# A change to a kernel

A Trainium2 kernel in raw Bass. Each change is traced through the code before it is run; then its result is given, and at the end why.

## The inputs

From the reference program:

~~~python
D_MODEL = 2048
BATCH = 1
SEQ = 512
DEPTH = 1
MIX_W = D_MODEL
ATT_W = MIX_W // 2
HEAD_DIM = 128
N_ATT_HEADS = ATT_W // HEAD_DIM
CONV_W = MIX_W // 4
CONV_TAPS = 3
POOL_W = MIX_W - ATT_W - CONV_W
POOL_WINDOWS = (2, 4, 8, 16)
POOL_GROUP = POOL_W // len(POOL_WINDOWS)
Q_BLOCK = 128
LN_EPS = 1e-5
DEEPNORM_ALPHA = (2 * DEPTH) ** 0.25
DEEPNORM_BETA = (8 * DEPTH) ** -0.25
IN_WIDTHS = (ATT_W, ATT_W, ATT_W, ATT_W, N_ATT_HEADS,
             CONV_W, CONV_W, CONV_W, CONV_W, POOL_W, POOL_W)
IN_W = sum(IN_WIDTHS)
IN_SPLITS = tuple(sum(IN_WIDTHS[:i + 1]) for i in range(len(IN_WIDTHS) - 1))
CHUNK = 64
D_MIX = D_MODEL
ATTN_WIDTH = D_MIX // 2
SSD_WIDTH = D_MIX - ATTN_WIDTH
ATTN_HEAD_DIM = 128
ATTN_Q_HEADS = ATTN_WIDTH // ATTN_HEAD_DIM
ATTN_KV_HEADS = 2
ROPE_THETA = 500000.0
ROPE_PARTIAL_DIV = 4
IDX_HEADS = 16
IDX_HEAD_DIM = 64
IDX_TOPK_MAX = 256
SSD_HEAD_DIM = 64
SSD_HEADS = SSD_WIDTH // SSD_HEAD_DIM
SSD_GROUPS = 4
SSD_STATE = 128
SSD_CONV = 4
def setup_inputs(seed=0):
    out = dict(first_inputs(seed))
    for name, value in second_inputs(seed + 1).items():
        if name != "x":
            out[name + "_2"] = value
    return out
def setup_inputs(seed=0):
    import zlib
    import numpy as np
    out = dict(_drawn_inputs(seed))
    spreads = {}
    factors = {'pool_scale': 4.027, 'conv_b_2': 8.0, 'd_skip_2': 2.692, 'ln_b_2': 5.569}
    for name, (base, spread) in spreads.items():
        noise = np.random.default_rng([zlib.crc32(name.encode()), seed]).standard_normal(out[name].shape)
        drawn = base * np.exp(spread * noise) if base else spread * noise
        out[name] = __import__('jax').numpy.asarray(drawn.astype(out[name].dtype))
    for name, factor in factors.items():
        out[name] = (out[name] * factor).astype(out[name].dtype)
    return out
~~~

## The kernel

This version passes the check below. Parts that the changes do not touch are left out, as marked.

~~~python
from contextlib import ExitStack, contextmanager
import concourse.bass as bass
from concourse import mybir
import numpy as np
P = 128
S = 512
D = 2048
QB = S // P
KT = D // P
UNIT = 1024
UK = UNIT // P
HEADS = 8
# ... lines 13 to 27 left out
T_SSD = T_MISC + 1
# ... lines 29 to 48 left out
class Steps:
    def __init__(self, eng, sem):
        self.eng, self.sem, self.n, self.off = eng, sem, 0, 0
    def __call__(self, ins):
        ins.then_inc(self.sem, 1)
# ... lines 54 to 56 left out
    def loop(self, start, end, per):
        n0 = self.n
        with self.eng.Fori(start, end) as i:
            self.off = (i - start) * per
            yield i
            assert self.n - n0 == per, (self.n - n0, per)
        self.off = 0
        self.n = n0 + per * (end - start)
# ... lines 65 to 70 left out
def block_kernel(nc, x_t, x_rows, w_fg, stream, params, pool_w, ln1, ln2, rope_idx, rope_qk, out):
    fp32, fp32r = mybir.dt.float32, mybir.dt.float32r
    ACT, ALU, AX = mybir.ActivationFunctionType, mybir.AluOpType, mybir.AxisListType.X
    MULT, ADD, SUB, MIN, MAX = ALU.mult, ALU.add, ALU.subtract, ALU.min, ALU.max
    h_rows = nc.dram_tensor("h_rows", [S, D], fp32, kind="Internal").ap()
    decay_dram = nc.dram_tensor("decay_dram", [2 * SSD_HEADS, S], fp32, kind="Internal").ap()
    cum_dram = nc.dram_tensor("cum_dram", [HEADS, S], fp32, kind="Internal").ap()
    with ExitStack() as ctx:
        def sb(name, shape, dt=fp32):
            return ctx.enter_context(nc.sbuf_tensor(name, shape, dt))
        def sem(name):
# ... lines 82 to 87 stand in the diff
        w_hi = sb("w_hi", [P, 4, UNIT], fp32r)
        w_lo = sb("w_lo", [P, 4, UNIT], fp32r)
        kT_at = nc.sbuf_base
        kT = sb("kT", [P, 2, S])
        vN_at = nc.sbuf_base
        vN = sb("vN", [P, 2, QB, P])
        qT_at = nc.sbuf_base
        qT = sb("qT", [P, S])
        vT = sb("vT", [P, S])
        gT = sb("gT", [P, S])
        gate = sb("gate", [P, S])
        tmp = sb("tmp", [P, S])
# ... lines 100 to 105 stand in the diff
        ident = sb("ident", [P, P])
        upper = sb("upper", [P, P])
        last_row = sb("last_row", [P, P])
        ones = sb("ones", [P, P])
        par = sb("par", [P, NPAR])
        cumT = sb("cumT", [SSD_HEADS, S])
        cumN = sb("cumN", [P, QB, 16])
        dtN = sb("dtN", [P, QB, 16])
        wN = sb("wN", [P, QB, 16])
        ecumN = sb("ecumN", [P, QB, 16])
        widxN = sb("widxN", [P, QB, 16])
        chunk_decay = sb("chunk_decay", [P, QB, 16])
        nmax = sb("nmax", [P, QB])
        rowsum = sb("rowsum", [P, QB])
        rinv = sb("rinv", [P, QB])
        stats = sb("stats", [P, QB, 4, 6])
        mv = sb("mv", [P, QB, 2])
        rstd = sb("rstd", [P, QB, 2])
        top8 = sb("top8", [P, QB, 8])
        ea = sb("ea", [SSD_HEADS, 1])
        table_of = sb("table_of", [P, 1])
        late_hi = [nc.alloc_sbuf_tensor_at("late_hi0", [P, UNIT], fp32r, offset=kT_at),
# ... lines 128 to 133 stand in the diff
        gamma = probsT[:, :, :].rearrange("p a b -> p (a b)")
        beta = wide[:, :]
        gamma1 = [kT[:, 0, :], kT[:, 1, :], rope_q[:, 0, :], rope_q[:, 1, :]]
        beta1 = [vN[:, 0, :, :].rearrange("p j n -> p (j n)"), vN[:, 1, :, :].rearrange("p j n -> p (j n)"), qT, vT]
        xdt = wide[:, 0:1024].rearrange("p (c f) -> p c f", c=QB)
        states = wide[:, 1024:2048].rearrange("p (c f) -> p c f", c=QB)
        resid = [bias, probs]
        fg_raw = vN[:, 0, 0, :].rearrange("p (k c) -> p k c", k=KT)
        fg_w = w_hi[:, 0:2, :].rearrange("p s (k c) -> p (s k) c", c=P)
        def end_slot(blk, v):
            return (v + 2 * (T_BACK1 + 12, T_BACK2 + 12)[blk]) % 4
# ... lines 145 to 154 left out
        k_idx = vN[:, 1, :, :].rearrange("p j n -> p (j n)")
        blank = probs[:, 3, 0:P]
        XBC = [probs, feats]
        Z = [[probsT[:, 0, :], probsT[:, 1, :]], [feats[:, 4, :], feats[:, 5, :]]]
        LB = [rope_q[:, 0, :], rope_q[:, 1, :], vN[:, 0, :, :].rearrange("p j n -> p (j n)"), gate[:, :]]
        EB = [probsT[:, 3, :], qT[:, :], kT[:, 0, :], kT[:, 1, :]]
        SQ = [tmp[:, :], probsT[:, 2, :]]
        QI = [probs[:, 0, :], probs[:, 1, :], probs[:, 2, :], probs[:, 3, :], probsT[:, 0, :], probsT[:, 1, :],
              feats[:, 0, :], feats[:, 1, :]]
        RELU = [[vT, qT, gate], [bias[:, 0, :], vN[:, 0, :, :].rearrange("p j n -> p (j n)"), probsT[:, 3, :]]]
        banks = [ctx.enter_context(nc.psum_tensor(f"bank{i}", [P, S], fp32)) for i in range(8)]
        ACC, B, O, M = banks[0:2], banks[2:6], banks[6], banks[7]
        SETS = [B, [ACC[1], ACC[0], O, M]]
        BACK_SETS = [SETS, SETS[::-1]]
        TURNED = [B, [ACC[1], ACC[0], B[0], B[1]], [B[2], B[3], O, B[0]], [M, B[1], B[2], B[3]]]
        SCORES = [[B[1], B[2], B[3]], [B[0], O, M]]
# ... lines 171 to 173 left out
        def scores_of(t, i, half):
            return [B[3], O][half] if t <= NARROW else SCORES[half][i - 1]
# ... lines 176 to 180 left out
        first_hi, first_ready = sem("first_hi"), sem("first_ready")
        half_loaded, warm_set = sem("half_loaded"), sem("warm_set")
        par_loaded, poolw_loaded = sem("par_loaded"), sem("poolw_loaded")
        rope_i_loaded, rope_q_loaded = sem("rope_i_loaded"), sem("rope_q_loaded")
        consts, waits_passed = sem("consts"), sem("waits_passed")
        plane_hi, planes_ready = sem("plane_hi"), sem("planes_ready")
        act_steps, dve_steps, pool_steps = sem("act_steps"), sem("dve_steps"), sem("pool_steps")
        fg_turn = sem("fg_turn")
        cum_ready, cum_turned = sem("cum_ready"), sem("cum_turned")
        cum_stored, cum_loaded = sem("cum_stored"), sem("cum_loaded")
        scores_done, logits_ready = sem("scores_done"), sem("logits_ready")
# ... lines 192 to 197 stand in the diff
        ln_loaded, rows_taken = sem("ln_loaded"), sem("rows_taken")
        var_ready, root_ready, rstd_ready = sem("var_ready"), sem("root_ready"), sem("rstd_ready")
        rows_scaled = sem("rows_scaled")
        rest_normed, rows_summed = sem("rest_normed"), sem("rows_summed")
        rows_turned, rows_stored = sem("rows_turned"), sem("rows_stored")
        rest_scaled, act_scaled, bank_scaled = sem("rest_scaled"), sem("act_scaled"), sem("bank_scaled")
        ln1_loaded = [sem(f"ln1_loaded{db}") for db in range(4)]
        decay_kept, decay_loaded = sem("decay_kept"), [sem(f"decay_loaded{r}") for r in range(4)]
        prep_turn, prep_turned = sem("prep_turn"), sem("prep_turned")
        prep_ready, decay_spread = sem("prep_ready"), sem("decay_spread")
# ... lines 208 to 282 left out
        def _(pool):
# ... lines 284 to 305 left out
            def rope_k(g):
                k, sines = kT[:, g, :], (vT, gT)[g][:, :]
# ... lines 308 to 312 left out
            def end_low_parts(blk):
                for v in LAST_ORDER:
                    s = end_slot(blk, v)
                    pool.wait_ge(hi_ready, end_value(blk, v))
                    if v >= 6:
                        ins = nc.gpsimd.tensor_sub(late_lo[blk][v - 6][:, :], raw[:, s, :], late_hi[v - 6][:, :].bitcast(fp32))
                    else:
                        ins = nc.gpsimd.tensor_sub(w_lo[:, s, :], raw[:, s, :], w_hi[:, s, :].bitcast(fp32))
                    ins.then_inc(lo_ready, 1)
# ... lines 322 to 337 left out
        def _(pe):
            def mm(o, a, b, start=True, stop=True):
                return nc.tensor.matmul(o, a, b, start=start, stop=stop)
# ... lines 341 to 343 left out
            def project_first():
                pe.wait_ge(first_ready, 2)
                for e in range(KT):
# ... lines 347 to 350 left out
                    hi, lo = w_hi[:, 2 + u, P * k:P * k + P], w_lo[:, 2 + u, P * k:P * k + P]
                    mm(M[:, :], fg_w[:, e, :], planes_hi[:, e, :], e == 0, False)
                    fg_last = mm(M[:, :], fg_w[:, e, :], planes_lo[:, e, :], False, e == KT - 1)
                    if k == UK - 1:
                        fg_last.then_inc(unit_used, 1)
                    mm(ACC[1][:, :], hi, planes_hi[:, e, :], e == 0, False)
                    mm(ACC[1][:, :], hi, planes_lo[:, e, :], False, False)
                    last = mm(ACC[1][:, :], lo, planes_hi[:, e, :], False, e == KT - 1)
                last.then_inc(unit_used, 2)
            def project(tile, acc_before, planes_cut=None, after={}):
# ... lines 361 to 363 left out
                for u in range(2):
                    s = 2 * p + u
                    pe.wait_ge(lo_ready, 4 * m + s - 3)
                    for k in range(UK):
# ... lines 368 to 370 left out
                        hi, lo = w_hi[:, s, P * k:P * k + P], w_lo[:, s, P * k:P * k + P]
                        mm(ACC[p][:, :], hi, planes_hi[:, e, :], e == 0, False)
                        mm(ACC[p][:, :], hi, planes_lo[:, e, :], False, False)
                        last = mm(ACC[p][:, :], lo, planes_hi[:, e, :], False, e == KT - 1)
# ... lines 375 to 378 left out
            def project_half(tile, half, acc_before=None, after_unit={}):
# ... lines 380 to 382 left out
                tokens = slice(256 * half, 256 * half + 256)
                for u in range(2):
# ... lines 385 to 387 left out
                    for k in range(UK):
# ... lines 389 to 391 left out
                        hi, lo = w_hi[:, s, P * k:P * k + P], w_lo[:, s, P * k:P * k + P]
                        mm(ACC[p][:, tokens], hi, planes_hi[:, e, tokens], e == 0, False)
                        mm(ACC[p][:, tokens], hi, planes_lo[:, e, tokens], False, False)
                        last = mm(ACC[p][:, tokens], lo, planes_hi[:, e, tokens], False, e == KT - 1)
# ... lines 396 to 399 left out
            def head_scores(g):
                for i in range(QB):
                    n = P * (i + 1)
                    mm(B[i][:, 0:n], qT[:, P * i:n], kT[:, g, 0:n]).then_inc(scores_done, 1)
            def head_turn(a):
                for i in range(QB):
                    pe.wait_ge(probs_scaled, 4 * a + i + 1)
                    for j in range(i + 1):
                        last = turn(B[j][:, P * i:P * i + P], probs[:, i, P * j:P * j + P])
                last.then_inc(probs_turned, 1)
            def head_pv(a, g, dst=O):
                pe.wait_ge(probsT_ready, a + 1)
                for j in range(QB):
                    last = mm(dst[:, P * j:S], vN[:, g, j, :], probsT[:, j, P * j:S], j == 0, j == QB - 1)
                last.then_inc(pv_done, 1)
            def turn_v(dst, src):
                for j in range(QB):
                    last = turn(dst[:, P * j:P * j + P], src[:, P * j:P * j + P])
                last.then_inc(v_turned, 1)
# ... lines 419 to 432 stand in the diff
                    last = turn(O[:, 8 * i:8 * i + 8], cumT[0:HEADS, P * i:P * i + P])
                last.then_inc(cum_turned, 1)
            pe.wait_ge(warm_set, 1)
            for _ in range(14):
                mm(O[:, 0:P], blank, blank)
            project_first()
            pe.wait_ge(consts, 1)
            project(tile_at(T_HEAD1, 1), None)
            project(tile_at(T_HEAD1, 2), 2, after={UK - 1: turn_cum})
            project(tile_at(T_HEAD1, 3), 3, after={UK - 1: lambda: turn_head_v(0)})
            for h in range(1, HEADS):
# ... lines 444 to 464 left out
            def pool_window(g):
                pe.wait_ge(pool_in, 4 - g)
                mm(O[:, :], poolw[:, g, :], tmp[:, :]).then_inc(pool_done, 1)
            for n, g in enumerate((3, 2, 1, 0)):
# ... lines 469 to 472 left out
            def back_products(blk, db, n, s, k, r, end):
                e, rows, o = BACK_ORDER[blk][n], slice(P * r, P * r + P), BACK_SETS[blk][db % 2][r][:, :]
                if db == 3 and n >= 12:
                    hi, lo = late_hi[n // 2 - 6][:, S * k:S * k + S], late_lo[blk][n // 2 - 6][:, S * k:S * k + S]
                else:
                    hi, lo = w_hi[:, s, S * k:S * k + S], w_lo[:, s, S * k:S * k + S]
                mm(o, planes_hi[:, e, rows], hi, n == 0, False)
                mm(o, planes_hi[:, e, rows], lo, False, False)
                return mm(o, planes_lo[:, e, rows], hi, False, end)
# ... lines 482 to 540 left out
            def prepare():
                pe.wait_ge(prep_turn, 5)
                srcs = [cumT[:, :]] + [bias[0:SSD_HEADS, k, :] for k in range(4)]
                for k, src in enumerate(srcs):
                    for i in range(QB):
                        c = 64 * k + 16 * i
                        last = turn(M[:, c:c + 16], src[:, P * i:P * i + P])
                last.then_inc(prep_turned, 1)
            def spread_decay():
                pe.wait_ge(prep_ready, 1)
                mm(O[:, 0:64], last_row[:, :], ecumN[:, :, :].rearrange("p c h -> p (c h)")).then_inc(decay_spread, 1)
            def idx_scores(t, i):
# ... lines 553 to 562 left out
                for half in range(2):
                    lanes = slice(64 * half, 64 * half + 64)
                    bank = scores_of(t, i, half)
                    if t == NARROW + 1 and bank is M:
                        pe.wait_ge(ssd_exp, EXP_STEPS * (GROUPS - 1) + 5)
                    mm(bank[:, 0:n], QI[t][lanes, P * i:n], k_idx[lanes, 0:n]).then_inc(idx_scored, 1)
            def idx_between(first=None, second=None):
                after = {}
                for t, places in ((first, (1, 4, 7)), (second, (9, 12, 14))):
                    if t is not None:
                        for i, e in enumerate(places):
# ... lines 574 to 578 left out
            def ssd_turn(g):
                xbc = XBC[g % 2]
                pe.wait_ge(silu_done, 4 * g + 4)
                for c in range(QB):
                    chunk = slice(P * c, P * c + P)
                    last = mm(B[0][:, chunk], xbc[:, 0, chunk], xbc[:, 1, chunk])
                last.then_inc(ssd_mm, 1)
                for src, dst in ((0, B[3]), (2, O), (3, M)):
                    if src == 3 and g >= 2:
                        pe.wait_ge(ssd_exp, EXP_STEPS * (g - 2) + 5)
                    for c in range(QB):
                        chunk = slice(P * c, P * c + P)
                        last = turn(dst[:, chunk], xbc[:, src, chunk])
                    last.then_inc(ssd_mm, 1)
            def ssd_states(g):
                pe.wait_ge(ssd_vec, VEC_STEPS * g + 3)
                for c in range(QB - 1):
                    dst = (B[3] if c < 2 else O)[:, 256 * (c % 2):256 * (c % 2) + 256]
                    last = mm(dst, vT[:, P * c:P * c + P], states[:, c, :])
                last.then_inc(ssd_mm, 1)
            def ssd_heads(g, pair):
                pe.wait_ge(ssd_vec, VEC_STEPS * g + 10 + 2 * pair)
                dst = B[1 + pair]
                for c in range(QB):
                    chunk = slice(P * c, P * c + P)
                    for half in range(2):
                        r, lanes = 2 * pair + half, slice(64 * half, 64 * half + 64)
                        mm(dst[lanes, chunk], xdt[:, c, 64 * r:64 * r + 64], LB[r][:, chunk], True, c == 0)
                    for half in range(2 if c else 0):
                        r, lanes = 2 * pair + half, slice(64 * half, 64 * half + 64)
                        last = mm(dst[lanes, chunk], states[:, c, 64 * r:64 * r + 64], EB[r][:, chunk], False, True)
                        if c == QB - 1:
                            last.then_inc(ssd_mm, 1)
            def ssd_squares(g):
                pe.wait_ge(ssd_vec, VEC_STEPS * g + 13 + (3 if g < GROUPS - 1 else 0))
                mm(M[:, :], ones[:, :], SQ[0]).then_inc(ssd_mm, 1)
# ... lines 615 to 646 left out
            turn_v(O, feats[:, 2, :])
            turn_v(M, feats[:, 3, :])
            project(tile_at(T_HEAD2, 1), T_HEAD2 - SK)
            pe.wait_ge(k_roped, 2)
            pe.wait_ge(v_ready, HEADS + 2)
            def attn_start2(g, h_ready):
                pe.wait_ge(q_roped, h_ready)
                head_scores(g)
            for g, lo_h, hi_h in ((0, 1, 5), (1, 5, 8)):
                with pe.Fori(lo_h, hi_h) as h:
# ... lines 657 to 661 left out
                    head_pv(a, g)
# ... lines 663 to 666 left out
            project_back(1, T_BACK2, {1: lambda: head_turn(a), 3: lambda: head_pv(a, 1, B[0])}, {})
        @block.scalar
        def _(act):
            step = Steps(act, act_steps)
            def signal(ins, s, value):
                ins.then_inc(s, 1)
                act.wait_ge(s, value)
            def round_first(u, cols, loaded, value):
                act.wait_ge(loaded, 16)
                signal(nc.scalar.activation(w_hi[:, 2 + u, cols], raw[:, 2 + u, cols], ACT.Copy), first_hi, value)
            def round_unit(m, s, value=None, used=None):
                act.wait_ge(unit_used, 4 * m + s - 3 if used is None else used)
                act.wait_ge(raw_loaded[s], 16 * m if s < 2 else 16 * (m + 1))
                signal(nc.scalar.activation(w_hi[:, s, :], raw[:, s, :], ACT.Copy), hi_ready,
                       4 * m + s - 3 if value is None else value)
            def round_end(blk):
                for v in LAST_ORDER:
                    t, s, value = (T_BACK1, T_BACK2)[blk] + 12 + v // 2, end_slot(blk, v), end_value(blk, v)
                    if v < 6:
                        round_unit(t // 2, s, value)
# ... lines 687 to 690 left out
                    signal(nc.scalar.activation(late_hi[v - 6][:, :], raw[:, s, :], ACT.Copy), hi_ready, value)
            def turn_round(tile):
                m, p = tile
                for u in range(2):
                    round_unit(m + 1, 2 * p + u)
            def take(tile, dst, count, func=ACT.Copy):
                m, p = tile
                act.wait_ge(unit_used, 4 * m + 2 * p + 2)
                signal(nc.scalar.activation(dst, ACC[p][:, :], func), acc_taken, count)
            def take_gate(tile, count):
                take(tile, gate[:, :], count, ACT.Silu)
# ... lines 702 to 709 left out
                           probs_ready, 4 * a + i + 1)
            def load_cum_row(a):
                act.dma_start(cum_rows, cum_dram[a:a + 1, :].to_broadcast([P, S])).then_inc(cum_loaded, 16)
            def cut_hi(k, value):
                signal(nc.scalar.activation(planes_hi[:, k, :], feats[:, k, :], ACT.Copy), plane_hi, value)
            def cut_early(blk, first):
                act.wait_ge(unit_used, 2 * first - 1)
                act.wait_ge(feat_done, 24 * blk + EARLY)
                for n in range(EARLY):
                    cut_hi(BACK_ORDER[blk][n], 16 + 32 * blk + n + 1)
# ... lines 720 to 725 stand in the diff
            act.wait_ge(fg_loaded, 16)
            signal(nc.scalar.activation(fg_w[:, :, 0:HEADS], fg_raw, ACT.Copy), first_hi, 1)
            round_first(0, slice(0, S), half_loaded, 2)
            for c, (k0, k1) in enumerate(X_CUTS):
                act.wait_ge(x_loaded[c], 16)
                for k in range(k0, k1):
                    cut_hi(k, k + 1)
                if c == 2:
                    round_first(0, slice(S, UNIT), raw_loaded[2], 3)
                if c == 4:
                    round_first(1, slice(0, UNIT), raw_loaded[3], 4)
            act.wait_ge(par_loaded, 16)
            turn_round((0, 0))
            xs = tmp[0:HEADS, :]
            ls = gate[0:HEADS, :]
            act.wait_ge(unit_used, 2)
            signal(nc.scalar.activation(xs, M[0:HEADS, :], ACT.Identity,
                                        bias=par[0:HEADS, PC["b_f"]:PC["b_f"] + 1]), acc_taken, 1)
            act.wait_ge(fg_turn, 1)
            step(nc.scalar.activation(ls, ls, ACT.Exp))
            signal(nc.scalar.activation(ls, ls, ACT.Ln, bias=1.0), fg_turn, 2)
            for j, dst in enumerate((qT[:, :], kT[:, 0, :], vT[:, :])):
# ... lines 748 to 753 stand in the diff
                if j == 2:
                    act.wait_ge(cum_stored, 16)
                    load_cum_row(0)
            t = tile_at(T_HEAD1, 3)
# ... lines 758 to 764 stand in the diff
                head_exps(h - 1)
                load_table(ACT.Silu)
                load_cum_row(h)
                for j, dst in enumerate((qT[:, :], kT[:, 0, :], vT[:, :])):
# ... lines 769 to 776 stand in the diff
            head_exps(HEADS - 1)
            load_table(ACT.Silu)
            def conv_tiles(j):
                for k, dst in enumerate((qT[:, :], kT[:, 0, :], vT[:, :], gate[:, :])):
                    t = tile_at(T_CONV, k, j, 4)
                    turn_round(t)
                    if k == 0:
                        act.wait_ge(feat_done, HEADS + j)
                    take(t, dst, T_CONV + 4 * j + k + 1, ACT.Silu if k == 3 else ACT.Copy)
            for k, dst in enumerate((qT[:, :], kT[:, 0, :], vT[:, :], gate[:, :])):
                t = tile_at(T_CONV, k)
                turn_round(t)
# ... lines 789 to 794 stand in the diff
                conv_tiles(j)
            for n in range(4):
                t = tile_at(T_POOL, 2 * n)
                turn_round(t)
                act.wait_ge(feat_done, HEADS + 4 + n)
                take_gate(t, T_POOL + 2 * n + 1)
                t = tile_at(T_POOL, 2 * n + 1)
                if n < 3:
                    turn_round(t)
                else:
                    cut_early(0, T_BACK1)
                take(t, padded[:, 16:16 + S], T_POOL + 2 * n + 2)
            def back_and_norm(blk, first, rows_in, after_cut):
                act.wait_ge(unit_used, 2 * first)
                act.wait_ge(feat_done, 16 * blk + 15)
                for n in range(EARLY, KT):
                    if n == KT - 1:
                        turn_round(tile_at(first, 0))
                        turn_round(tile_at(first, 1))
# ... lines 814 to 825 left out
                if blk:
                    for db in range(4):
                        cols = slice(S * db, S * db + S)
                        act.dma_start(gamma1[db][:, :], ln1[0:1, cols].to_broadcast([P, S])).then_inc(ln1_loaded[db], 16)
                        act.dma_start(beta1[db][:, :], ln1[1:2, cols].to_broadcast([P, S])).then_inc(ln1_loaded[db], 16)
                    act.dma_start(gamma, ln2[0:1, :].to_broadcast([P, D])).then_inc(ln_loaded, 16)
                    act.dma_start(beta, ln2[1:2, :].to_broadcast([P, D])).then_inc(ln_loaded, 16)
                for db in range(4):
# ... lines 834 to 838 left out
                    else:
                        for q in ((2, 3), range(4), range(4))[db]:
                            turn_round(tile_at(first, 4 * db + q))
# ... lines 842 to 856 left out
                def cut_turned(r, blocks=range(4)):
                    for b in blocks:
                        n, bank = 4 * r + b + 1, TURNED[r][b]
                        if b < 2:
                            act.wait_ge(rows_turned, n)
                            for k in range(4):
                                cols, e = bank[:, P * k:P * k + P], 4 * b + k
                                ins = nc.scalar.activation(cols, cols, ACT.Identity,
                                                           bias=par[:, PC["ln1_b"] + e:PC["ln1_b"] + e + 1],
                                                           scale=par[:, PC["ln1_g"] + e:PC["ln1_g"] + e + 1])
                            signal(ins, act_scaled, 2 * r + b + 1)
                        else:
                            act.wait_ge(bank_scaled, 2 * r + b - 1)
                        signal(nc.scalar.activation(
                            planes_hi[:, 4 * b:4 * b + 4, P * r:P * r + P],
                            bank[:, :].rearrange("p (k n) -> p k n", k=4), ACT.Copy), plane_hi, 32 + n)
# ... lines 873 to 875 left out
                if blk == 0:
# ... lines 877 to 886 left out
                    round_unit(m, 2, used=end_used - 3)
                    round_unit(m, 3, used=end_used - 1)
                    cut_turned(2, [0])
                    root(3)
                    round_unit(m + 1, 0)
                    scale_rows(3, half_row(3, 0))
                    round_unit(m + 1, 1)
# ... lines 894 to 903 left out
            back_and_norm(0, T_BACK1, x_rows, {EARLY: lambda: turn_round(tile_at(T_POOL, 7))})
            SK = BACK_TILES
            act.wait_ge(planes_ready, 48)
            turn_round(tile_at(T_MISC, 0))
            R = [bias[0:SSD_HEADS, k, :] for k in range(4)]
# ... lines 909 to 912 left out
            turn_round(tile_at(T_SSD, 0))
# ... lines 914 to 923 left out
            def ssd_tile(it, k):
# ... lines 925 to 928 left out
                elif n:
                    round_unit(m + 1, 2 * p)
                    if it < GROUPS and 1 <= k <= 4:
                        ssd_silu(it, k - 1)
                    round_unit(m + 1, 2 * p + 1)
# ... lines 934 to 949 left out
            def ssd_root(g):
                act.wait_ge(ssd_mm, squared(g))
                n = EXP_STEPS * g + 5
                signal(nc.scalar.activation(gT[:, :], M[:, :], ACT.Ln, bias=EPS, scale=1.0 / 256), ssd_exp, n)
# ... lines 954 to 966 left out
            def idx_tile(tile, first=None, second=None):
# ... lines 968 to 970 left out
                round_unit(m + 1, 2 * p)
                if second is not None:
                    relu_scores(second)
                round_unit(m + 1, 2 * p + 1)
# ... lines 975 to 992 left out
            for k, dst in enumerate((kT[:, 0, :], kT[:, 1, :], feats[:, 2, :], feats[:, 3, :])):
# ... lines 994 to 996 left out
                else:
                    turn_round(t)
                take(t, dst, T_KV - SK + k + 1)
            t = tile_at(T_HEAD2, 0)
            turn_round(t)
            act.wait_ge(idx_summed, 48)
            take(t, tmp[:, :], T_HEAD2 - SK + 1)
            for g, src in ((0, O), (1, M)):
                act.wait_ge(v_turned, HEADS + 1 + g)
                signal(nc.scalar.activation(vN[:, g, :, :].rearrange("p j n -> p (j n)"), src[:, :], ACT.Copy),
                       v_ready, HEADS + 1 + g)
            t = tile_at(T_HEAD2, 1)
            turn_round(t)
            take_gate(t, T_HEAD2 - SK + 2)
            load_table(ACT.Exp)
            def head_tiles2(h):
# ... lines 1013 to 1015 left out
                turn_round(t)
# ... lines 1017 to 1019 left out
                if isinstance(h, int):
                    round_unit(t[0] + 1, 2 * t[1])
                    cut_early(1, T_BACK2)
                    round_unit(t[0] + 1, 2 * t[1] + 1)
                else:
                    turn_round(t)
# ... lines 1026 to 1028 left out
            with step.loop(1, HEADS - 1, 2) as h:
# ... lines 1030 to 1033 left out
        def _(dve):
            V = nc.vector
            step = Steps(dve, dve_steps)
            def signal(ins, s, value):
                ins.then_inc(s, 1)
                dve.wait_ge(s, value)
# ... lines 1040 to 1057 left out
            def head_softmax(a):
                for i in range(QB):
                    n = P * (i + 1)
                    dve.wait_ge(scores_done, 4 * a + i + 1)
                    step(stt(probs[:, i, 0:n], B[i][:, 0:n], -SCALE, bias[:, i, 0:n], MULT, ADD))
# ... lines 1063 to 1069 left out
                           probs_scaled, 4 * a + i + 1)
            def head_take_turned(a):
                dve.wait_ge(probs_turned, a + 1)
                for j in range(QB):
                    ins = V.tensor_copy(probsT[:, j, P * j:S], B[j][:, P * j:S])
                    if j < QB - 1:
                        step(ins)
                    else:
                        signal(ins, probsT_ready, a + 1)
            def head_finish(a, tile, count, gate_taken, src=O):
                dve.wait_ge(pv_done, a + 1)
# ... lines 1081 to 1089 stand in the diff
                       first_ready, value)
            V.memset(blank, 0.0).then_inc(warm_set, 1)
            dve.wait_ge(first_hi, 1)
            signal(V.tensor_sub(fg_w[:, :, 32:32 + HEADS], fg_raw, fg_w[:, :, 0:HEADS].bitcast(fp32)), first_ready, 1)
            first_low(0, slice(0, S), 2)
            cut_lo(0, 1)
            for k in range(1, 4):
                cut_lo(k, k + 1)
            first_low(0, slice(S, UNIT), 3)
            for k in range(4, UK):
                cut_lo(k, k + 1)
            first_low(1, slice(0, UNIT), 4)
            for k in range(UK, KT):
                cut_lo(k, k + 1)
            xs, ls = tmp[0:HEADS, :], gate[0:HEADS, :]
            fg_low = probs[0:HEADS, 1, :]
            dve.wait_ge(unit_used, 2)
            step(V.tensor_copy(fg_low, M[32:32 + HEADS, :]))
            dve.wait_ge(acc_taken, 1)
            step(V.tensor_add(xs, xs, fg_low))
            signal(stt(ls, xs, -1.0, xs, MULT, MIN), fg_turn, 1)
            dve.wait_ge(consts, 1)
            step(V.memset(probs[0:HEADS, 0, :], 1.0))
            dve.wait_ge(fg_turn, 2)
            step(stt(xs, xs, 0.0, ls, MIN, SUB))
# ... lines 1115 to 1134 stand in the diff
                step(V.tensor_mul(padded[:, 16:16 + S], kT[:, 0, :], vT[:, :]))
                step(V.tensor_scalar(tmp[:, :], padded[:, 14:14 + S], col("conv_w", 3 * j), None, MULT))
                for c in (1, 2):
                    step(stt(tmp[:, :], padded[:, 14 + c:14 + c + S], col("conv_w", 3 * j + c), tmp[:, :], MULT, ADD))
                step(V.tensor_mul(tmp[:, :], tmp[:, :], qT[:, :]))
                signal(V.tensor_mul(feats[:, at(HEADS + j), :].rearrange("p a n -> p (a n)"), tmp[:, :], gate[:, :]),
                       feat_done, HEADS + j + 1)
            with step.loop(0, 4, 5) as j:
                conv_mixer(j)
            flat = probs[:, :, :].rearrange("p a b -> p (a b)")
            bufs = [flat[:, 0:16 + S], flat[:, 16 + S:2 * (16 + S)]]
            for b in bufs:
                step(V.memset(b[:, 0:16], 0.0))
            for n, g in enumerate((3, 2, 1, 0)):
# ... lines 1149 to 1152 left out
                src = padded
                for lev in range(g + 1):
                    dst = bufs[lev % 2]
                    sh = 1 << lev
                    step(V.tensor_add(dst[:, 16:16 + S], src[:, 16:16 + S], src[:, 16 - sh:16 - sh + S]))
                    src = dst
                step(stt(tmp[:, :], src[:, 16:16 + S], 1.0 / w, padded[:, 16:16 + S], MULT, SUB))
                step(V.tensor_mul(tmp[:, 0:w - 1], src[:, 16:16 + w - 1], par[:, PC["inv_count"]:PC["inv_count"] + w - 1]))
                signal(V.tensor_sub(tmp[:, 0:w - 1], tmp[:, 0:w - 1], padded[:, 16:16 + w - 1]), pool_in, n + 1)
                dve.wait_ge(pool_done, n + 1)
                signal(stt(feats[:, 12 + g, :], O[:, :], col("pool_scale", g), gate[:, :], MULT, MULT),
                       feat_done, 12 + n + 1)
            cut_back(0, EARLY, KT)
            def back_and_norm(blk, first):
# ... lines 1167 to 1193 left out
                def scale_turned(r):
                    for b in (2, 3):
                        dve.wait_ge(rows_turned, 4 * r + b + 1)
                        for k in range(4):
                            cols, e = TURNED[r][b][:, P * k:P * k + P], 4 * b + k
                            ins = V.tensor_scalar(cols, cols, col("ln1_g", e), col("ln1_b", e), MULT, ADD)
                        signal(ins, bank_scaled, 2 * r + b - 1)
# ... lines 1201 to 1251 left out
            def rope(dst, src, lanes, table, mask, ins_signal, value, scratch):
                waited()
                step(V.stream_shuffle(scratch[0:lanes, :], src[0:lanes, :], mask))
                step(V.tensor_mul(scratch[0:lanes, :], scratch[0:lanes, :], table[0:lanes, 1, :]))
                step(V.tensor_mul(dst[0:lanes, :], src[0:lanes, :], table[0:lanes, 0, :]))
                ins = V.tensor_add(dst[0:lanes, :], dst[0:lanes, :], scratch[0:lanes, :])
                if ins_signal is None:
                    step(ins)
                else:
                    signal(ins, ins_signal, value)
            swap8 = [i + 8 if i < 8 else i - 8 if i < 16 else i for i in range(32)]
            swap16 = [(i + 16) % 32 for i in range(32)]
            R = [bias[0:SSD_HEADS, k, :] for k in range(4)]
            misc, rates = ACC[T_MISC % 2], B[0][0:SSD_HEADS, :]
# ... lines 1266 to 1274 left out
            for c in range(QB):
                chunk = slice(P * c, P * c + P)
                step(V.tensor_tensor_scan(cumT[:, chunk], R[2][:, chunk], rates[:, chunk], 0.0, MULT, ADD))
            for c in range(QB):
                chunk, end = slice(P * c, P * c + P), P * c + P - 1
                ins = V.tensor_scalar(R[1][:, chunk], cumT[:, chunk], -1.0, cumT[:, end:end + 1], MULT, ADD)
                if c < QB - 1:
                    step(ins)
                else:
                    signal(ins, prep_turn, 3)
            dve.wait_ge(prep_turn, 4)
            signal(V.tensor_mul(R[1], R[1], R[0]), prep_turn, 5)
            def take_prepared():
                dve.wait_ge(prep_turned, 1)
                for k, dst in enumerate((cumN, dtN, wN, ecumN, widxN)):
                    ins = V.tensor_copy(dst[:, :, :], M[:, 64 * k:64 * k + 64].rearrange("p (c h) -> p c h", c=QB))
                    if k < 4:
                        step(ins)
                    else:
                        signal(ins, prep_ready, 1)
            def take_decay():
                dve.wait_ge(decay_spread, 1)
                step(V.tensor_copy(chunk_decay[:, :, :], O[:, 0:64].rearrange("p (c h) -> p c h", c=QB)))
            def conv_tile(n):
# ... lines 1299 to 1305 left out
                src, dst, ch = ACC[(T_SSD + n) % 2], XBC[it % 2][:, k, :], 4 * it + k
                step(V.tensor_scalar(dst, src[:, :], col("conv_w2", 4 * ch + 3), col("conv_b2", ch), MULT, ADD))
                for back in (1, 2, 3):
                    ins = stt(dst[:, back:S], src[:, 0:S - back], col("conv_w2", 4 * ch + 3 - back), dst[:, back:S], MULT, ADD)
                    if back < 3:
                        step(ins)
                    else:
                        signal(ins, acc_taken, T_SSD - SK + n + 1)
            def ssd_rows(g):
                vv0 = VEC_STEPS * g
                dve.wait_ge(ssd_mm, turned(g, 2))
                signal(V.tensor_copy(vT[:, :], B[3][:, :]), ssd_vec, vv0 + 1)
                for t, src in ((0, O), (1, M)):
                    dve.wait_ge(ssd_mm, turned(g, 3 + t))
                    for col_of, dst in ((dtN, xdt), (wN, states)):
                        for h in range(2):
                            d = dst[:, :, P * t + 64 * h:P * t + 64 * h + 64]
                            x = src[:, :].rearrange("p (c f) -> p c f", c=QB)[:, :, 64 * h:64 * h + 64]
                            ins = V.tensor_mul(d, x, col_of[:, :, at(4 * g + 2 * t + h)].to_broadcast([P, QB, 64]))
                            if col_of is wN and h:
                                signal(ins, ssd_vec, vv0 + 2 + t)
                            else:
                                step(ins)
            def segments(g, r):
                dve.wait_ge(decay_loaded[r], 32 * (g + 1))
                for c in range(QB):
                    cols = LB[r][:, P * c:P * c + P]
                    ins = V.tensor_scalar(cols, cols, cumN[:, c, at(4 * g + r)], 0.0, SUB, MIN)
                    if c < QB - 1:
                        step(ins)
                    else:
                        signal(ins, ssd_vec, segmented(g, r))
            def operands(g, r, value):
                dve.wait_ge(ssd_exp, EXP_STEPS * g + r + 1)
                L, E = LB[r], EB[r]
                step(V.tensor_mul(L, L, B[0][:, :]))
                signal(V.tensor_mul(E, E, XBC[g % 2][:, 1, :]), ssd_vec, VEC_STEPS * g + value)
            def ssd_carry(g):
                dve.wait_ge(ssd_mm, MM_STEPS * g + 5)
                step(V.tensor_copy(states[:, 1, :], B[3][:, 0:256]))
                for c in (1, 2):
# ... lines 1347 to 1349 left out
                    ins = V.tensor_add(new, new, (B[3][:, 256:512] if c == 1 else O[:, 0:256]))
                    if c == 1:
                        step(ins)
                    else:
                        signal(ins, ssd_vec, carried(g))
            def ssd_gated(g):
                dve.wait_ge(ssd_mm, MM_STEPS * g + 9)
                dve.wait_ge(acc_taken, T_SSD - SK + 6 * g + 6)
                for t in range(2):
                    sq, z = SQ[t], Z[g % 2][t]
                    step(stt(sq, XBC[g % 2][:, 2 + t, :], col("d_skip", 2 * g + t), B[1 + t][:, :], MULT, ADD))
# ... lines 1361 to 1368 left out
            def sum_scores(t):
                for i in range(1, QB):
                    for half in range(2):
# ... lines 1372 to 1375 left out
                        if t == 0 and half == 0:
                            ins = V.tensor_scalar(bias[:, i, 0:w], relu, wi, None, MULT)
                        else:
                            ins = stt(bias[:, i, 0:w], relu, wi, bias[:, i, 0:w], MULT, ADD)
                        signal(ins, idx_summed, n)
# ... lines 1381 to 1389 left out
            for it in range(1, GROUPS + 1):
# ... lines 1391 to 1394 left out
                scores = B[0][:, :].rearrange("p (c n) -> p c n", c=QB)
# ... lines 1396 to 1443 left out
            def shuffle_k(g):
                dve.wait_ge(acc_taken, T_KV - SK + 1 + g)
                signal(V.stream_shuffle((vT, gT)[g][:, :], kT[:, g, :], swap16), k_shuffled, g + 1)
            def rope_head(h):
                dve.wait_ge(acc_taken, T_HEAD2 - SK + 2 * h + 1)
                rope(qT, tmp, P, rope_q, swap16, q_roped, h + 1, padded[:, 16:16 + S])
# ... lines 1450 to 1471 left out
            def head2(h):
# ... lines 1473 to 1475 left out
                head_take_turned(a)
                rope_head(h)
            with step.loop(1, HEADS - 1, 14) as h:
# ... lines 1479 to 1490 left out
            head_take_turned(a)
            cut_back(1, 8, 9)
            head_finish(a, HEADS - 1, 32, T_HEAD2 - SK + 2 * HEADS, B[0])
            cut_back(1, 9, KT)
            back_and_norm(1, T_BACK2)
def rope_table(rows, cols):
    rot = cols // 4
# ... lines 1498 to 1502 left out
    table = np.zeros((rows, cols, 2, S), f32)
# ... lines 1504 to 1509 left out
def tile_units(w, cols):
    t = np.zeros((D, P), np.float32)
    used = np.asarray(cols) >= 0
    t[:, :len(cols)][:, used] = w[:, np.asarray(cols)[used]]
# ... lines 1514 to 1579 left out
~~~

## The check

Each version is built for the chip and then run in the instruction-level simulator with its race detector on. The run must end, and the outputs must be finite and agree with the reference within bounds. A version can fail by a data race, a semaphore race, a deadlock, NaN or inf, wrong values, a read of memory that it has not written, or a refusal by the build. The simulator fills memory that was never written with NaN and refuses most reads of bytes that still belong to an earlier tile.

## Change 1, to the kernel above

~~~diff
--- before.py
+++ after.py
@@ -82,6 +82,7 @@
             return ctx.enter_context(nc.semaphore(name))
         planes_hi = sb("planes_hi", [P, KT, S], fp32r)
         planes_lo = sb("planes_lo", [P, KT, S], fp32r)
+        feats_at = nc.sbuf_base
         feats = sb("feats", [P, KT, S])
         raw_at = nc.sbuf_base
         raw = sb("raw", [P, 4, UNIT])
@@ -100,6 +101,7 @@
         padded = sb("padded", [P, 16 + S])
         bias = sb("bias", [P, QB, S])
         probs = sb("probs", [P, QB, S])
+        probsT_at = nc.sbuf_base
         probsT = sb("probsT", [P, QB, S])
         wide = sb("wide", [P, D])
         rope_q = sb("rope_q", [P, 2, S])
@@ -128,6 +130,15 @@
                    nc.alloc_sbuf_tensor_at("late_hi1", [P, UNIT], fp32r, offset=vN_at)]
         late_lo = [[nc.alloc_sbuf_tensor_at(f"late_lo{blk}{i}", [P, UNIT], fp32r, offset=a + i * 4 * UNIT)
                     for i in range(2)] for blk, a in ((0, qT_at), (1, raw_at + 2 * 4 * UNIT))]
+        spare = feats_at + HEADS * 4 * S
+        q_hi = nc.alloc_sbuf_tensor_at("q_hi", [P, S], fp32r, offset=spare)
+        q_lo = nc.alloc_sbuf_tensor_at("q_lo", [P, S], fp32r, offset=spare + 4 * S)
+        k_hi = nc.alloc_sbuf_tensor_at("k_hi", [P, S], fp32r, offset=spare + 2 * 4 * S)
+        k_lo = nc.alloc_sbuf_tensor_at("k_lo", [P, S], fp32r, offset=spare + 3 * 4 * S)
+        pT_lo = nc.alloc_sbuf_tensor_at("pT_lo", [P, 3, S], fp32r, offset=spare + 4 * 4 * S)
+        v_lo = nc.alloc_sbuf_tensor_at("v_lo", [P, 3, P], fp32r, offset=spare + 7 * 4 * S)
+        v_hi = nc.alloc_sbuf_tensor_at("v_hi", [P, 3, P], fp32r, offset=kT_at + 4 * S)
+        pT_hi = nc.alloc_sbuf_tensor_at("pT_hi", [P, 3, S], fp32r, offset=probsT_at)
         causal = rope_q[:, 1, :]
         cum_rows = rope_q[:, 0, :]
         poolw = probsT[:, 0, :].rearrange("p (g d) -> p g d", g=4)
@@ -192,6 +203,7 @@
         probs_ready, probs_scaled = sem("probs_ready"), sem("probs_scaled")
         probs_turned, probsT_ready, pv_done = sem("probs_turned"), sem("probsT_ready"), sem("pv_done")
         feat_done = sem("feat_done")
+        qk_hi, qk_ready, v_high, pT_high = sem("qk_hi"), sem("qk_ready"), sem("v_high"), sem("pT_high")
         v_turned, v_ready = sem("v_turned"), sem("v_ready")
         pool_in, pool_done = sem("pool_in"), sem("pool_done")
         resid_loaded = [sem("resid_loaded0"), sem("resid_loaded1")]
@@ -419,14 +431,27 @@
             def turn_head_v(h):
                 pe.wait_ge(acc_taken, T_HEAD1 + 4 * h + 3)
                 turn_v(M, vT)
+            def three(o, a_hi, a_lo, b_hi, b_lo, start, stop):
+                mm(o, a_hi, b_hi, start, False)
+                mm(o, a_hi, b_lo, False, False)
+                return mm(o, a_lo, b_hi, False, stop)
             def attn_start1(a):
                 pe.wait_ge(acc_taken, T_HEAD1 + 4 * a + 2)
-                head_scores(0)
+                mm(B[0][:, 0:P], qT[:, 0:P], kT[:, 0, 0:P]).then_inc(scores_done, 1)
+                pe.wait_ge(qk_ready, 2 * a + 2)
+                for i in range(1, QB):
+                    n = P * (i + 1)
+                    three(B[i][:, 0:n], q_hi[:, P * i:n], q_lo[:, P * i:n], k_hi[:, 0:n], k_lo[:, 0:n], True, True)\
+                        .then_inc(scores_done, 1)
             def attn_pv1(a):
                 pe.wait_ge(v_ready, a + 1)
                 if a:
                     pe.wait_ge(feat_done, a)
-                head_pv(a, 0)
+                pe.wait_ge(probsT_ready, a + 1)
+                for j in range(QB - 1):
+                    cols = slice(P * j, S)
+                    three(O[:, cols], v_hi[:, j, :], v_lo[:, j, :], pT_hi[:, j, cols], pT_lo[:, j, cols], j == 0, False)
+                mm(O[:, S - P:S], vN[:, 0, QB - 1, :], probsT[:, QB - 1, S - P:S], False, True).then_inc(pv_done, 1)
             def turn_cum():
                 pe.wait_ge(cum_ready, 1)
                 for i in range(QB):
@@ -720,6 +745,19 @@
             act.dma_start(fg_raw, w_fg).then_inc(fg_loaded, 16)
             act.dma_start(feats[:, 0:1, :], x_t[:, 0:1, :]).then_inc(x_loaded[0], 16)
             act.dma_start(par[:, :], params).then_inc(par_loaded, 16)
+            def round_qk(h, j):
+                dst, src = ((q_hi[:, :], qT[:, :]), (k_hi[:, :], kT[:, 0, :]))[j]
+                signal(nc.scalar.activation(dst, src, ACT.Copy), qk_hi, 2 * h + j + 1)
+            def round_v(tile, h):
+                m, p = tile
+                round_unit(m + 1, 2 * p)
+                act.wait_ge(v_turned, h + 1)
+                signal(nc.scalar.activation(v_hi[:, :, :].rearrange("p j n -> p (j n)"), M[:, 0:3 * P], ACT.Copy), v_high, h + 1)
+                round_unit(m + 1, 2 * p + 1)
+            def round_probs(a):
+                act.wait_ge(probs_turned, a + 1)
+                for j in range(QB - 1):
+                    signal(nc.scalar.activation(pT_hi[:, j, P * j:S], B[j][:, P * j:S], ACT.Copy), pT_high, 3 * a + j + 1)
             act.wait_ge(warm_set, 1)
             step(nc.scalar.activation(table_of[:, :], blank[:, 0:1], ACT.Copy))
             act.wait_ge(fg_zeroed, 1)
@@ -748,6 +786,8 @@
                 t = tile_at(T_HEAD1, j)
                 turn_round(t)
                 take(t, dst, T_HEAD1 + j + 1)
+                if j < 2:
+                    round_qk(0, j)
                 if j == 1:
                     act.wait_ge(cum_ready, 1)
                     act.dma_start(cum_dram, cumT[0:HEADS, :]).then_inc(cum_stored, 16)
@@ -758,7 +798,7 @@
             act.wait_ge(cum_ready, 1)
             act.wait_ge(consts, 1)
             load_table(ACT.Silu)
-            turn_round(t)
+            round_v(t, 0)
             take_gate(t, T_HEAD1 + 4)
             load_table(ACT.Exp)
             for h in range(1, HEADS):
@@ -769,8 +809,12 @@
                     t = tile_at(T_HEAD1, j, h, 4)
                     turn_round(t)
                     take(t, dst, T_HEAD1 + 4 * h + j + 1)
+                    if j < 2:
+                        round_qk(h, j)
+                    if j == 1:
+                        round_probs(h - 1)
                 t = tile_at(T_HEAD1, 3, h, 4)
-                turn_round(t)
+                round_v(t, h)
                 act.wait_ge(feat_done, h)
                 take_gate(t, T_HEAD1 + 4 * h + 4)
                 load_table(ACT.Exp)
@@ -789,6 +833,8 @@
                 if k == 3:
                     act.wait_ge(feat_done, HEADS)
                 take(t, dst, T_CONV + k + 1, ACT.Silu if k == 3 else ACT.Copy)
+                if k == 1:
+                    round_probs(HEADS - 1)
             act.wait_ge(feat_done, HEADS)
             act.dma_start(poolw, pool_w).then_inc(poolw_loaded, 16)
             with step.loop(1, 4, 0) as j:
@@ -1081,9 +1127,27 @@
                 dve.wait_ge(acc_taken, gate_taken)
                 signal(V.tensor_mul(feats[:, at(tile), :].rearrange("p a n -> p (a n)"), src[:, :], gate[:, :]),
                        feat_done, count)
-            def take_v(g, count):
+            def take_v(count):
                 dve.wait_ge(v_turned, count)
-                signal(V.tensor_copy(vN[:, g, :, :].rearrange("p j n -> p (j n)"), M[:, :]), v_ready, count)
+                step(V.tensor_copy(vN[:, 0, QB - 1, :], M[:, 3 * P:S]))
+                dve.wait_ge(v_high, count)
+                signal(V.tensor_sub(v_lo[:, :, :].rearrange("p j n -> p (j n)"), M[:, 0:3 * P],
+                                    v_hi[:, :, :].rearrange("p j n -> p (j n)").bitcast(fp32)), v_ready, count)
+            def low_qk(h):
+                for j, (lo, hi, src) in enumerate(((q_lo, q_hi, qT[:, :]), (k_lo, k_hi, kT[:, 0, :]))):
+                    dve.wait_ge(qk_hi, 2 * h + j + 1)
+                    signal(V.tensor_sub(lo[:, :], src, hi[:, :].bitcast(fp32)), qk_ready, 2 * h + j + 1)
+            def low_probs(a):
+                dve.wait_ge(probs_turned, a + 1)
+                step(V.tensor_copy(probsT[:, QB - 1, S - P:S], B[QB - 1][:, S - P:S]))
+                for j in range(QB - 1):
+                    cols = slice(P * j, S)
+                    dve.wait_ge(pT_high, 3 * a + j + 1)
+                    ins = V.tensor_sub(pT_lo[:, j, cols], B[j][:, cols], pT_hi[:, j, cols].bitcast(fp32))
+                    if j < QB - 2:
+                        step(ins)
+                    else:
+                        signal(ins, probsT_ready, a + 1)
             def first_low(u, cols, value):
                 dve.wait_ge(first_hi, value)
                 signal(V.tensor_sub(w_lo[:, 2 + u, cols], raw[:, 2 + u, cols], w_hi[:, 2 + u, cols].bitcast(fp32)),
@@ -1115,20 +1179,22 @@
             signal(V.tensor_tensor_scan(cumT[0:HEADS, :], probs[0:HEADS, 0, :], xs, 0.0, MULT, ADD), cum_ready, 1)
             dve.wait_ge(cum_turned, 1)
             step(V.tensor_copy(cumN[:, :, 0:HEADS], O[:, 0:32].rearrange("p (i h) -> p i h", i=QB)))
-            take_v(0, 1)
-            with step.loop(1, HEADS, 15) as h:
+            low_qk(0)
+            take_v(1)
+            with step.loop(1, HEADS, 16) as h:
                 a = h - 1
                 logit_bias(a)
                 head_softmax(a)
                 head_scale(a)
-                head_take_turned(a)
+                low_probs(a)
+                low_qk(h)
                 head_finish(a, a, a + 1, T_HEAD1 + 4 * a + 4)
-                take_v(0, h + 1)
+                take_v(h + 1)
             a = HEADS - 1
             logit_bias(a)
             head_softmax(a)
             head_scale(a)
-            head_take_turned(a)
+            low_probs(a)
             head_finish(a, a, a + 1, T_HEAD1 + 4 * a + 4)
             def conv_mixer(j):
                 dve.wait_ge(acc_taken, T_CONV + 4 * j + 4)
~~~

### Trace

1. The diff, hunk by hunk.
- `feats_at`, `probsT_at`: record addresses only.
- Aliases: `q_hi`, `q_lo`, `k_hi`, `k_lo` on feats 8 to 11; `pT_lo` on 12 to 14; `v_lo` on 15; `v_hi` on `kT[:, 1, :]`; `pT_hi` on `probsT[:, 0:3, :]`.
- Four semaphores: `qk_hi`, `qk_ready`, `v_high`, `pT_high`.
- PE: `three`; `attn_start1` and `attn_pv1` rewritten, using banks B and O.
- ACT: `round_qk`, `round_v`, `round_probs`, and their calls; `round_v` replaces two `turn_round` calls.
- DVE: `take_v` rewritten; `low_qk` and `low_probs` added; loop count 15 becomes 16.

2. Sizes. feats is 16 rows of 2048 bytes. `spare` is row 8. `pT_lo` takes 3 × 2048 bytes, rows 12 to 14. `v_lo` starts at row 15 and takes 3·128·4 = 1536 bytes. `v_hi` also takes 1536 bytes, inside the second 2048 of kT, so vN is untouched. All lie inside existing tensors.

3. Is x still being read from feats 8 to 15 when `q_hi` is written? `round_qk(0, 0)` follows `take`, which waits for `unit_used` of the first projection. That projection multiplies both planes for every e up to 15, so the cuts of feats precede it; its exact plane waits are in left-out lines. On the far side, `conv_mixer(0)` writes feats 8 after `head_finish(7)`, whose `dve.wait_ge(pv_done, a + 1)` follows every phase-one reader on PE. Rows 12 to 15 are written later still.

4. Loop count. Old `head_take_turned` had three `step` calls, as does `low_probs`: one copy plus j = 0, 1. `take_v` adds one, and `low_qk` uses `signal` only. So 15 + 1 = 16 agrees.

5. `q_hi` reuse, h = 4. ACT runs `head_exps(3)` before the takes of head 4. Those exps depend on logits that DVE forms after `dve.wait_ge(scores_done, 4 * a + i + 1)`, and score 3 carries the last `three`. PE has therefore finished with `q_hi` and `k_hi`. DVE writes `q_lo` after that same wait. At h = 0 there is no earlier reader. For head 7, `attn_start1(7)` needs `qk_ready` 16, which `low_qk(7)` supplies on the last trip.

6. Can these waits form a cycle? DVE signals `probsT_ready` in `low_probs(a)` before waiting in `low_qk(h)`, and ACT issues both `round_qk(h, ·)` before `round_probs(h - 1)`. When ACT stops there, the units of the v and gate tiles have been rounded and the q and k accumulators taken, so PE can advance to `head_turn(a)`. In `round_v`, the first unit's round waits for that unit's use, then for `v_turned`; `turn_head_v` needs only the v take, already issued. The printed lines show no cycle; the PE loop body is left out.

7. Probabilities. For a = 0, DVE copies B[3] while ACT reads B[0], B[1], B[2]. DVE reads B[j] only after `dve.wait_ge(pT_high, 3 * a + j + 1)`, when ACT's read of that bank has ended. ACT may be on B[1] while DVE is on B[0], a different bank. A mid trip, a = 3, waits for 10, 11, 12; the last, a = 7, for 22, 23, 24, produced by `round_probs(HEADS - 1)` in the convolution tiles. Columns P·j to S are just those written by `head_turn`, and just those read by `three`.

8. Values in `attn_pv1`. The j = 0 product starts over all 512 columns of O, and the others accumulate. Block 3 still uses `vN[:, 0, 3]` and `probsT[:, 3, 384:512]`; DVE writes both before its final signals. `tensor_sub` has one PSUM input and one SBUF input, and writes SBUF, which is legal. Each hi/lo subtraction reads the source that was rounded, so the arithmetic is sound.

9. `v_hi` reuse. ACT writes head h's `v_hi` after `v_turned` h + 1, but before `feat_done` h. Might PE still read the old one in `attn_pv1(h - 1)`? `turn_head_v(h)` overwrites M with no visible `v_ready` wait of its own; the visible waiter in this phase is `attn_pv1`. If it stands earlier on PE, the turn's increment implies those matmuls ended, since the Trainium skill's TensorE page says matmuls complete in program order. The loop body deciding the placement is left out, so no fault is claimed here. `v_lo` is ordered by `head_finish`.

10. Bank M after `v_turned` is another matter. DVE runs `dve.wait_ge(v_turned, count)` and immediately `step(V.tensor_copy(vN[:, 0, QB - 1, :], M[:, 3 * P:S]))`. ACT runs `act.wait_ge(v_turned, h + 1)` and then an activation from `M[:, 0:3 * P]`. M is one 2 KiB bank: ACT reads bytes 0 to 1535 and DVE bytes 1536 to 2047, on all 128 partitions.

11. Does any line separate these two reads? `dve.wait_ge(v_high, count)` comes after the copy, so it guards only the subtraction. ACT has no wait on a DVE step there. For count 1, both may start once the first turn ends; for count 4 or 8, DVE arrives from `head_finish` and ACT from `round_unit`, with the same shared value. The ACT rounding of 1024 elements may delay it past the short copy, but that is timing, not an edge.

12. Do two reads matter? The Trainium skill's PSUM page says that ScalarE and VectorE reads of one bank and quadrant at once raise a collision, disjoint columns included, and that readers mostly get wrong data. Compare the passing forget-gate code: ACT reads `M[0:HEADS, :]` while DVE reads `M[32:32 + HEADS, :]`, also released by one value of `unit_used`, but in different quadrants, which that page allows. The new pair shares all four quadrants. Whether the detector counts a read against a read is not shown.

13. Weighing. Aliases, counts and the other handshakes hold on the printed lines. The one concrete conflict is the unordered ACT and DVE access to bank M at the first `take_v(1)`, repeated for every head. The likeliest failure is a PSUM bank conflict reported as a race. If read pairs are not checked, the version should pass, so the forecast is only moderately firm.

Verdict before the run: it fails with a data race (chance of passing: 46 in 100).

### Result

The version failed with a data race.

~~~text
PsumBankConflict: PSUM bank conflict (core 0): Activation READ(bank7) and the earlier DVE READ(bank7) both use PSUM bank 7, partitions 0-31, and nothing orders them: the earlier instruction is DVE instruction #31 and engine Activation is only synchronized with DVE instructions through #27.
Prior Instruction I-10353 : DVE TensorCopy wait:S[v_turned]>=1 out=[dt.float32@vN_set+384:[[1024, 128], [1, 128]]] in=[dt.float32@bank7_set+384:[[512, 128], [1, 128]]]  update:S[dve_steps]++1
Current Instruction I-8086 : ACT Activation wait:S[v_turned]>=1 out=[dt.float32r@v_hi_61_set:[[384, 128], [1, 384]]] in=[dt.float32@bank7_set:[[512, 128], [1, 384]], 0, 1, 0] func=ActivationFunctionType.Copy  update:S[v_high]++1
~~~

## Trying a fix

Steps 10 to 12 found this: bank7 is M, I-10353 is the DVE copy in `take_v`, and I-8086 is the activation in `round_v`. Both wait only for `v_turned` 1. Moving the copy behind the existing `v_high` wait supplies the missing order for every head.

~~~diff
--- before.py
+++ after.py
@@ -1130,6 +1130,6 @@
             def take_v(count):
                 dve.wait_ge(v_turned, count)
+                dve.wait_ge(v_high, count)
                 step(V.tensor_copy(vN[:, 0, QB - 1, :], M[:, 3 * P:S]))
-                dve.wait_ge(v_high, count)
                 signal(V.tensor_sub(v_lo[:, :, :].rearrange("p j n -> p (j n)"), M[:, 0:3 * P],
                                     v_hi[:, :, :].rearrange("p j n -> p (j n)").bitcast(fp32)), v_ready, count)
~~~

`v_high` is raised when ACT's read of M completes, so both DVE reads now follow it. DVE already needed that wait before signalling `v_ready`, so no new dependency cycle appears, and the loop still has 16 steps. In `low_probs` DVE and ACT read different banks until `pT_high` orders them. The remaining risk is a hidden fault in the reuse of `v_hi` or `pT_hi`, which likely depends on the left-out PE loop; passing is the likelier outcome. Chance of passing: 80 in 100.

The patched version passed the check.

The pass confirms that the order on bank M was the only fault the check still found, and shows no fault in the reuse of `v_hi` or `pT_hi`, which the forecast tied to left-out lines; the patched version was not run on a chip. The patch cures the fault and keeps the whole split. It takes away the overlap of the block 3 copy with ACT's read of M, which is the fault itself. No other printed place needs mending.

## Why change 1 failed

The rule that decides is bank and quadrant, not address: the PSUM page of the Trainium skill gives it, and it covers two reads as well as a read and a write. Before the change DVE alone emptied M, with one copy of the whole bank behind `v_turned`, so no second reader had to be ordered.

A chip is exposed too: that page measured overlapping ScalarE and VectorE reads of one bank and quadrant raising `PSUM_COLLISION`, with mostly wrong data. Whether these two overlap in time on a chip is not run.

The trace in hindsight. The forecast before the run was right. Steps 10 to 12 decided it. Step 12's comparison with the forget-gate reads also holds: partitions 0 to 7 against 32 to 39.

Step 12's doubt whether a read against a read is counted, repeated in step 13, is settled: the message names two READs.

Steps 3, 6 and 9 rested partly on left-out lines; the pass of the patched version shows no fault there in the simulator.

To carry over. When a change splits the evacuation of one PSUM bank between ScalarE and VectorE, check that the two engines' reads, disjoint columns included, are ordered: whichever engine goes second must stand behind a wait, direct or through other engines, that implies the first one's read has completed, unless the two use different quadrants. The same holds where one of the accesses is a write.
